# A change to a kernel

A Trainium2 kernel in Tile. Each change is traced through the code before it is run; then its result is given, and at the end why.

## The inputs

From the reference program:

~~~python
D_MODEL = 1024
BATCH = 1
SEQ = 256
DEPTH = 1
LRU_WIDTH = 512
LRU_BLOCKS = 8
LRU_BD = LRU_WIDTH // LRU_BLOCKS
LRU_C = 8.0
CONV_W = 4
DIFF_HEADS = 4
DIFF_HD = 64
DIFF_QBLK = 128
SWA_HEADS = 8
SWA_KV_HEADS = 2
SWA_GROUP = SWA_HEADS // SWA_KV_HEADS
SWA_HD = 64
WINDOW = 128
SWA_BLK = WINDOW
N_BRANCHES = 3
BRANCH_WIDTH = 512
REL_BUCKETS = 32
REL_MAX_DIST = 128
N_ATTN_HEADS = DIFF_HEADS + SWA_HEADS
N_EXPERTS = 32
TOP_K = 4
D_FF = 1024
SWIGLU_LIMIT = 7.0
SWIGLU_ALPHA = 1.702
MOE_BLK = 128
NORM_EPS = 1e-6
NEG_INF = -1e30
IN_SPLITS = (LRU_WIDTH, LRU_WIDTH,
             DIFF_HEADS * 2 * DIFF_HD, DIFF_HEADS * 2 * DIFF_HD, DIFF_HEADS * 2 * DIFF_HD,
             SWA_HEADS * SWA_HD, SWA_KV_HEADS * SWA_HD, SWA_KV_HEADS * SWA_HD,
             N_BRANCHES * D_MODEL)
IN_WIDTH = sum(IN_SPLITS)
MEM_LEN = 256
SSM_WIDTH = 512
SSM_GROUP = 16
SSM_GROUPS = SSM_WIDTH // SSM_GROUP
SSM_STATE = 64
DSA_HEADS = 8
DSA_HEAD_DIM = 64
IDX_HEADS = 4
IDX_DIM = 64
def setup_inputs(seed=0):
    out = dict(first_inputs(seed))
    for name, value in second_inputs(seed + 1).items():
        if name != "x":
            out[name + "_2"] = value
    return out
def setup_inputs(seed=0):
    import zlib
    import numpy as np
    out = dict(_drawn_inputs(seed))
    spreads = {}
    factors = {'norm_mix': 3.009,
     'lru_ba': 8.0,
     'lru_bx': 8.0,
     'diff_qnorm': 3.5,
     'diff_knorm': 8.0,
     'diff_subln': 3.221,
     'swa_qnorm': 6.079,
     'swa_knorm': 4.982,
     'swa_sinks': 5.72,
     'b1': 4.225,
     'b2': 5.015,
     'g_mem_2': 8.0,
     'lam_re_2': 200.0,
     'c_re_2': 175.616,
     'g_q_2': 30.292,
     'g_k_2': 28.281,
     'g_qm_2': 8.0,
     'g_km_2': 8.0,
     'b_expert_2': 34.092,
     'lam_im_2': 64.0,
     'log_dt_2': 64.0,
     'b_re_2': 64.0,
     'b_im_2': 64.0,
     'c_im_2': 64.0,
     'w_glu_2': 4.536,
     'g_ffn_2': 6.79,
     'b_group_2': 8.0}
    for name, (base, spread) in spreads.items():
        noise = np.random.default_rng([zlib.crc32(name.encode()), seed]).standard_normal(out[name].shape)
        drawn = base * np.exp(spread * noise) if base else spread * noise
        out[name] = jnp.asarray(drawn.astype(out[name].dtype))
    for name, factor in factors.items():
        out[name] = (out[name] * factor).astype(out[name].dtype)
    return out
~~~

## The kernel

This version passes the check below. Parts that the changes do not touch are left out, as marked.

~~~python
import math
from contextlib import ExitStack
import numpy as np
import concourse.bass as bass
import concourse.tile as tile
from concourse import mybir
from concourse._compat import with_exitstack
F32 = mybir.dt.float32
F32R = mybir.dt.float32r
BF = mybir.dt.bfloat16
I32 = mybir.dt.int32
AF = mybir.ActivationFunctionType
# ... lines 13 to 15 left out
PSUM = bass.MemoryType.PSUM
DRAM = bass.MemoryType.DRAM
EPS = 1e-6
NEG = -1e30
LN2_HI = 0.693359375
LN2_LO = -2.12194440e-4
RMAGIC = 12582912.0
TWO_PI = 2.0 * math.pi
# ... lines 24 to 31 stand in the diff
    sel4 = np.zeros((128, 4))
    for j in range(4):
        sel4[32 * j, j] = 1
    parts = {
        "ident": np.eye(128), "anti": np.eye(128)[::-1], "strict": i[:, None] < i[None, :],
        "iota256": np.broadcast_to(np.arange(256), (128, 256)), "inv": np.broadcast_to(inv, (128, 32)), "sel4": sel4,
# ... lines 38 to 49 left out
    return {k: np.asarray(v, np.float32) for k, v in parts.items()}, hot.reshape(33, 766).astype(np.float32)
# ... lines 51 to 54 left out
def on_all(v):
    v = np.asarray(v).reshape(1, -1)
    return np.broadcast_to(v, (128, v.shape[1]))
def lay_out(g):
    consts, hot = shape_constants()
    first = {"c": as_columns(g["c"]), "norm_mix": as_columns(g["norm_mix"]), "b_ada": as_columns(g["b_ada"]),
             **{n: v for n, v in consts.items() if n != "anti"}}
    def blocks(w):
# ... lines 63 to 73 left out
    second["lru_wa"] = blocks(g["lru_wa"])
    second["lru_wx"] = blocks(g["lru_wx"])
# ... lines 76 to 94 left out
    return {"first": first, "second": second, "route": route, "third": third, "ssm": ssm, "route2": route2}, hot
def packed(g):
# ... lines 97 to 99 left out
    for n, p in packs.items():
        o = 0
        for k, v in p.items():
            spans[k] = (n, o, v.shape[1])
            o += v.shape[1]
# ... lines 105 to 107 left out
def two_block_kernel(ctx: ExitStack, tc: tile.TileContext, A, spans, out, stop=None, dbg=None, only=None):
# ... lines 109 to 111 left out
    ctx.enter_context(tc.manual_schedule())
    stacks = []
    def new_stack():
        stacks.append(ExitStack())
        return stacks[-1]
    NRING = 2
    ring = ctx.enter_context(tc.tile_pool(name="ring", bufs=NRING))
    const = ctx.enter_context(tc.tile_pool(name="const", bufs=1))
    res = ctx.enter_context(tc.tile_pool(name="res", bufs=1))
    dram = ctx.enter_context(tc.tile_pool(name="dram", bufs=1, space=DRAM))
    rings = [[ring, NRING, 0, "ring"]]
    def chunk(parts):
        i = next((i for i, r in enumerate(rings) if r[2] < r[1]), None)
        if i is None:
            for r in rings:
                r[2] = 0
            i = 0
        rings[i][2] += 1
        w = rings[i][0].tile([128, 4096], F32, tag="w", name="w")
        for view, src in parts(w):
            nc.sync.dma_start(view, src)
        return w
    opened = {}
    def open_ring(name, n, side):
        opened[name] = new_stack()
        pool = opened[name].enter_context(tc.tile_pool(name=name, bufs=n, side=side, reuse_waits="tile"))
        rings.append([pool, n, 0, name])
    def close_ring(name):
        opened.pop(name).close()
        rings[:] = [r for r in rings if r[3] != name]
    def load_cols(mat, c0, n):
# ... lines 143 to 148 stand in the diff
        eng.dma_start(packs[name], A[name])
    def C(name, k=0, n=1):
        pack, o, m = spans[name]
        return packs[pack][:, o + k:o + k + n]
    def CW(name):
        pack, o, m = spans[name]
        return packs[pack][:, o:o + m]
    load_pack(const, "first", nc.sync)
    ident = CW("ident")
    def rsqrt(pool, y, ms, scale, tag):
        n = ms.shape[1]
# ... lines 160 to 163 left out
        for _ in range(3):
# ... lines 165 to 167 left out
    def expm1_small(pool, q, s, x, tag):
        shape = list(x.shape)
        n = pool.tile(shape, F32, tag=tag + "n", name=tag + "n")
        f = pool.tile(shape, F32, tag=tag + "f", name=tag + "f")
# ... lines 172 to 182 left out
    def exp_small(pool, y, x, tag):
        q = pool.tile(list(x.shape), F32, tag=tag + "q", name=tag + "q")
        s = pool.tile(list(x.shape), F32, tag=tag + "s", name=tag + "s")
        expm1_small(pool, q, s, x, tag)
        V.scalar_tensor_tensor(y, q, 1.0, s, op0=OP.add, op1=OP.mult)
    def split(hi, lo, x, eng=None, scale=1.0, src=None):
        act(hi, x, AF.Copy, scale=scale)
        if isinstance(scale, float) and scale == 1.0:
            (eng or V).tensor_tensor(lo, x, hi.bitcast(F32), OP.subtract)
        else:
            V.scalar_tensor_tensor(lo, x, scale, hi.bitcast(F32), op0=OP.mult, op1=OP.subtract)
    class Weights:
        def __init__(self, pool, depth, specs):
            self.pool, self.depth, self.n, self.ready = pool, depth, 0, []
            self.blocks = self.all_blocks(specs)
            for _ in range(depth):
# ... lines 199 to 207 stand in the diff
                return
            hi, lo = (self.pool.tile([128, 512], F32R, tag=n, name=n, bufs=self.depth)[:, 0:w.shape[1]] for n in ("whi", "wlo"))
            split(hi, lo, w, G)
            self.n += 1
            self.ready.append((hi, lo))
        def product(self, ps, lhs, nk, done):
            hi, lo = lhs
            p = {}
            for h in range(0, nk, 4):
                for t in range(2):
                    for kk in range(4):
                        whi, wlo = self.ready[0 if t else kk]
                        k, tk = h + kk, slice(128 * t, 128 * t + 128)
                        if k == 0:
                            p[t] = ps(whi.shape[1])
                        PE.matmul(p[t], hi[:, k, tk], whi, start=(k == 0), stop=False)
                        PE.matmul(p[t], hi[:, k, tk], wlo, start=False, stop=False)
                        PE.matmul(p[t], lo[:, k, tk], whi, start=False, stop=(k == nk - 1))
                        if t:
                            self.ready.pop(0)
                            self.more()
                    if h + 4 == nk:
                        done(t, p[t])
                    yield
    class Lanes:
        def __init__(self, n):
            self.lanes, self.left = [[] for _ in range(n + 1)], {}
        def add(self, lane, name, *streams):
            self.left[name] = self.left.get(name, 0) + len(streams)
            for st in streams:
                self.lanes[lane].append([name, st, 0])
        def quick(self, name, st):
            self.add(-1, name, st)
# ... lines 241 to 256 left out
        def until(self, *names):
            while any(self.left.get(n) for n in names):
                yield
        def run(self, main):
            for _ in main:
                self.advance()
    xres = res.tile([128, 2, 1024], F32)
    if only and "mixer1" not in only:
        S.dma_start(xres, A["x"].rearrange("o (t p) d -> p (o t) d", p=128))
# ... lines 266 to 286 left out
    def pj_tiles(ps, bufs):
        return lambda n: ps.tile([128, 512], F32, tag="pj", name="pg", bufs=bufs)[:, 0:n]
    def mixer1(cx):
        ps = cx.enter_context(tc.tile_pool(name="psA", bufs=2, space=PSUM))
        tail = cx.enter_context(tc.tile_pool(name="tailA", bufs=1))
        merged = tail.tile([128, 2, 1024], F32)
        hT = [tail.tile([128, 8, 256], F32R, name=f"hT{i}") for i in range(2)]
        gm_bc = tail.tile([128, 1024], F32)
        main = new_stack()
        pa = main.enter_context(tc.tile_pool(name="pa1", bufs=1, side="right"))
        bias_t = pa.tile([128, 12, 256], F32)
        with tc.tile_pool(name="t0", bufs=1, side="right") as t0:
# ... lines 299 to 305 left out
            S.dma_start(hot, A["hot"])
            rb = t0.tile([33, 12], F32)
            V.memset(rb, NEG)
            S.dma_start(rb[0:32, :], A["rel_bias"])
# ... lines 310 to 318 left out
            pg = ps.tile([128, 512], F32, tag="pj", name="pg", bufs=2)
# ... lines 320 to 342 left out
        pa = main.enter_context(tc.tile_pool(name="pa2", bufs=1, side="right"))
        sm = main.enter_context(tc.tile_pool(name="smA", bufs=2, side="right"))
        dqT, dkT = (merged[:, i, :].rearrange("p (a b) -> p a b", a=4) for i in range(2))
        dv = pa.tile([128, 2, 512], F32)
# ... lines 347 to 349 left out
        lru = pa.tile([128, 4 * 1024 + 12], F32)
        grg, xc, ti = (lru[:, 1024 * i:1024 * i + 1024].rearrange("p (a b) -> p a b", a=4) for i in range(3))
# ... lines 352 to 354 left out
        def pair(name, tag):
            o[name] = [pa.tile([128, 4, 256], F32R, tag=f"o{tag}{i}", name=f"o{tag}{i}") for i in range(2)]
        pair("diff", 0)
        pair("swa", 1)
        lanes = Lanes(5)
# ... lines 360 to 424 left out
        def head_norm(p, nh, dh, q):
            n = nh * dh
            sq = sm.tile([128, 512], F32, tag="hsq", name="hsq", bufs=1)
            act(sq[:, :n], p, AF.Square)
            ms = sm.tile([128, nh], F32, tag="hms", name="hms")
            V.tensor_reduce(ms, sq[:, :n].rearrange("p (h d) -> p h d", d=dh), AX.X, OP.add)
            rs = sm.tile([128, nh], F32, tag="hrs", name="hrs")
            rsqrt(sm, rs, ms, 1.0 / dh, "hr")
            V.tensor_tensor(q, p.rearrange("p (h d) -> p h d", d=dh), rs.unsqueeze(2).to_broadcast([128, nh, dh]), OP.mult)
# ... lines 434 to 440 left out
        def on_tm(name, t, p):
            if name in ("dq", "dk", "sq"):
                q = sm.tile([128, 512], F32, tag="hq", name="hq")
                raw = sm.tile([128, 512], F32, tag="hraw", name="hraw", bufs=1)
                act(raw, p, AF.Copy)
                p = raw
                if name == "sq":
                    qv = q.rearrange("p (g k d) -> p k g d", g=4, k=2)
                    sq = sm.tile([128, 512], F32, tag="hsq", name="hsq", bufs=1)
                    act(sq, p, AF.Square)
                    ms = sm.tile([128, 8], F32, tag="hms", name="hms")
                    V.tensor_reduce(ms, sq.rearrange("p (h d) -> p h d", d=64), AX.X, OP.add)
                    rs = sm.tile([128, 8], F32, tag="hrs", name="hrs")
                    rsqrt(sm, rs, ms, 1.0 / 64, "hr")
                    for k in range(2):
                        V.tensor_tensor(qv[:, k], p[:, 256 * k:256 * k + 256].rearrange("p (g d) -> p g d", d=64),
                                        rs[:, 4 * k:4 * k + 4].unsqueeze(2).to_broadcast([128, 4, 64]), OP.mult)
                else:
                    head_norm(p, 8, 64, q.rearrange("p (h d) -> p h d", d=64))
                dst, gain = {"dq": (dqT, gq[:, 0:1]), "dk": (dkT, CW("diff_knorm")), "sq": (sqT, gq[:, 1:2])}[name]
                lanes.quick(name, finish_heads(q, 4, dst, gain, t))
            elif name == "dv":
                act(dv[:, t, :], p, AF.Copy)
            elif name == "skv":
                act(sv[:, t, :], p[:, 128:256], AF.Copy)
                q = sm.tile([128, 512], F32, tag="hq", name="hq")
                head_norm(p[:, 0:128], 2, 64, q[:, 0:128].rearrange("p (h d) -> p h d", d=64))
                lanes.quick(name, finish_heads(q, 1, skT.unsqueeze(1), CW("swa_knorm"), t))
            elif name == "xr":
                q = sm.tile([128, 512], F32, tag="hq", name="hq")
                act(q, p, AF.Copy)
                lanes.quick(name, finish_heads(q, 4, xpad[:, :, 3:259], 1.0, t))
            elif name == "gr":
                q = sm.tile([128, 512], F32, tag="hq", name="hq")
                act(q, p, AF.Square)
                V.tensor_scalar(q, q, 0.044715, 1.0, op0=OP.mult, op1=OP.add)
                V.tensor_tensor(q, q, p, OP.mult)
                act(q, q, AF.Tanh, scale=math.sqrt(2.0 / math.pi))
                V.scalar_tensor_tensor(q, q, 1.0, p, op0=OP.add, op1=OP.mult)
                lanes.quick(name, finish_heads(q, 4, grg, 1.0, t))
        def diff_stream(hp, b):
            yield from lanes.until("dq", "dk")
            W = 128 * (b + 1)
# ... lines 484 to 500 left out
            for a in range(2):
                V.tensor_scalar(s_[:, 1, a, :W], s_[:, 1, a, :W], rl[:, 1, a:a + 1], None, op0=OP.mult)
                V.scalar_tensor_tensor(s_[:, 0, a, :W], s_[:, 0, a, :W], rl[:, 0, a:a + 1], s_[:, 1, a, :W], op0=OP.mult, op1=OP.add)
# ... lines 504 to 509 left out
            act(aT[:, :, :b + 1, :], pt[:, :, :b + 1, :], AF.Copy)
            yield
            po = ps.tile([128, 2, 128], F32, tag="o", name="po")
            for a in range(2):
                for kt in range(b + 1):
                    PE.matmul(po[:, a, :], aT[:, a, kt, :], dv[:, kt, 128 * (2 * hp + a):128 * (2 * hp + a) + 128],
                              start=(kt == 0), stop=(kt == b))
            on = sm.tile([128, 256], F32, tag="on", name="on")
            act(on, po.rearrange("p a d -> p (a d)"), AF.Copy)
            head_norm(on, 2, 128, on.rearrange("p (h d) -> p h d", d=128))
# ... lines 520 to 523 left out
            split(*(x[:, 2 * hp:2 * hp + 2, 128 * b:128 * b + 128] for x in o["diff"]), pt, scale=gq[:, 2:3])
        def swa_stream(gp, b):
            yield from lanes.until("sq", "skv")
            W = 128 * (b + 1)
            sc = [ps.tile([128, 2, 256], F32, tag="sc", name="sc") for _ in range(2)]
            for a in range(2):
                for kv in range(2):
                    PE.matmul(sc[kv][:, a, :W], sqT[64 * kv:64 * kv + 64, 2 * gp + a, 128 * b:128 * b + 128],
                              skT[64 * kv:64 * kv + 64, :W], start=True, stop=True)
            s_ = sm.tile([128, 2, 2, 256], F32, tag="s", name="s")
            mx = sm.tile([128, 2, 2], F32, tag="mx", name="mx")
            for kv in range(2):
                h0 = 4 + 4 * kv + 2 * gp
                V.tensor_tensor(s_[:, kv, :, :W], sc[kv][:, :, :W], bias_t[:, h0:h0 + 2, 256 - W:256], OP.add)
                V.tensor_reduce(mx[:, kv, :], s_[:, kv, :, :W], AX.X, OP.max)
            sink = CW("swa_sinks").rearrange("p (k g) -> p k g", k=2)[:, :, 2 * gp:2 * gp + 2]
# ... lines 540 to 545 left out
            for kv in range(2):
                for a in range(2):
                    act(s_[:, kv, a, :W], s_[:, kv, a, :W], AF.Exp, bias=mx[:, kv, a:a + 1], accum_out=l[:, kv, a:a + 1])
# ... lines 549 to 551 left out
            for kv in range(2):
                for a in range(2):
                    V.tensor_scalar(s_[:, kv, a, :W], s_[:, kv, a, :W], rl[:, kv, a:a + 1], None, op0=OP.mult)
            yield 3
            aTs = []
            for a in range(2):
                pt = ps.tile([128, 2, 2, 128], F32, tag="tp", name="tpa")
                for kv in range(2):
                    for kt in range(b + 1):
                        PE.transpose(pt[:, kv, kt, :], s_[:, kv, a, 128 * kt:128 * kt + 128], ident)
                aT = sm.tile([128, 2, 2, 128], F32, tag="aT", name="aT", bufs=4)
                act(aT[:, :, :b + 1, :], pt[:, :, :b + 1, :], AF.Copy)
                aTs.append(aT)
            yield
            po = ps.tile([128, 2, 128], F32, tag="o", name="po")
            for a in range(2):
                for kt in range(b + 1):
                    for kv in range(2):
                        PE.matmul(po[64 * kv:64 * kv + 64, a, :], sv[:, kt, 64 * kv:64 * kv + 64], aTs[a][:, kv, kt, :],
                                  start=(kt == 0), stop=(kt == b))
            split(*(x[:, 2 * gp:2 * gp + 2, 128 * b:128 * b + 128] for x in o["swa"]), po)
            yield
        def lru_stream():
            yield from lanes.until("xr", "gr")
            wa = CW("lru_wa").rearrange("p (a b) -> p a b", a=4)
            wx = CW("lru_wx").rearrange("p (a b) -> p a b", a=4)
            cw = CW("conv_w")
            ta = xpad[:, :, 0:256]
            for i in range(4):
                V.tensor_scalar(xc[:, i, :], xpad[:, i, 3:259], cw[:, 12 + i:13 + i], CW("conv_b")[:, i:i + 1], op0=OP.mult, op1=OP.add)
                for tap in range(3):
                    V.scalar_tensor_tensor(xc[:, i, :], xpad[:, i, tap:tap + 256], cw[:, 4 * tap + i:4 * tap + i + 1],
                                           xc[:, i, :], op0=OP.mult, op1=OP.add)
                if i % 2:
                    yield
            for i in range(4):
                p = ps.tile([128, 2, 256], F32, tag="sc", name="sc")
                PE.matmul(p[:, 0, :], wa[:, i, :], xc[:, i, :], start=True, stop=True)
                PE.matmul(p[:, 1, :], wx[:, i, :], xc[:, i, :], start=True, stop=True)
                act(ta[:, i, :], p[:, 0, :], AF.Tanh, scale=0.5, bias=hb[:, i:i + 1])
                act(ti[:, i, :], p[:, 1, :], AF.Tanh, scale=0.5, bias=hb[:, 4 + i:5 + i])
                act(ta[:, i, :], ta[:, i, :], AF.Tanh, scale=sp[:, i:i + 1], bias=sp[:, i:i + 1])
                V.scalar_tensor_tensor(ti[:, i, :], ti[:, i, :], 1.0, xc[:, i, :], op0=OP.add, op1=OP.mult)
                if i % 2:
                    yield
            V.tensor_scalar(xc, ta, 1.0, None, op0=OP.add)
            V.reciprocal(xc, xc)
            act(ta, ta, AF.Sqrt)
            V.tensor_tensor(ti, ti, xc, OP.mult)
            V.tensor_scalar(xc, xc, 2.0, -1.0, op0=OP.mult, op1=OP.add)
            yield
            V.tensor_tensor(ti, ti, ta, OP.mult)
            for i in range(4):
                V.tensor_tensor_scan(ta[:, i, :], xc[:, i, :], ti[:, i, :], 0.0, op0=OP.mult, op1=OP.add)
            yield
# ... lines 607 to 628 stand in the diff
            return W.product(pj, hT, 8, lambda t, p: act(tg[n, dc][:, t, :], p, AF.Tanh, scale=0.5))
        def branch(n, dc, first):
            def done(t, p):
                g, mv = tg[n, dc][:, t, :], merged[:, t, 512 * dc:512 * dc + 512]
                if first:
                    V.scalar_tensor_tensor(mv, g, 1.0, p, op0=OP.add, op1=OP.mult)
                else:
                    V.scalar_tensor_tensor(g, g, 1.0, p, op0=OP.add, op1=OP.mult)
# ... lines 637 to 666 stand in the diff
                for k in range(4):
                    PE.matmul(p[:, 128 * k:128 * k + 128], mc[:, 16 + 4 * hf + k:17 + 4 * hf + k].to_broadcast([128, 128]),
                              ident, start=True, stop=True)
                act(gm_bc[:, 512 * hf:512 * hf + 512], p, AF.Copy)
        lanes.run(main1())
# ... lines 672 to 682 stand in the diff
                xv, mv = (x[:, t, 512 * dc:512 * dc + 512] for x in (xres, merged))
                V.tensor_tensor(mv, p, gm_bc[:, 512 * dc:512 * dc + 512], OP.mult)
                V.scalar_tensor_tensor(xv, mv, 0.5, xv, op0=OP.mult, op1=OP.add)
            for _ in W.product(pj, hT, 8, done):
                pass
# ... lines 688 to 690 left out
        cx.close()
# ... lines 692 to 705 left out
    def slots(pool, psp, sel, tag):
# ... lines 707 to 712 left out
        p = psp.tile([128, 2, 32], F32, tag="pj", name=tag + "pp")
# ... lines 714 to 719 left out
        p = psp.tile([1, 32], F32, tag="pj", name=tag + "pn")
# ... lines 721 to 725 left out
    def split3(pool, h, tag):
        parts = []
        for i in range(3):
            b = pool.tile([128, 2, 1024], BF, name=f"{tag}{i}")
            for t in range(2):
                act(b[:, t, :], h[:, t, :], AF.Copy)
                if i < 2:
                    V.tensor_tensor(h[:, t, :], h[:, t, :], b[:, t, :], OP.subtract)
            parts.append(b)
        return parts
    def route_logits(psp, tmp, hT, w, n, bias, lg):
        pl = psp.tile([128, 256], F32, tag="pj", name="pl")
        m = 32 if n == 32 else n
        if n == 32:
            for k in range(8):
                j = k % 4
                PE.matmul(pl[32 * j:32 * j + 32, :], w[:, k, :], hT[:, k, :], start=(k < 4), stop=(k >= 4))
            ls = tmp.tile([128, 256], F32, name="rls")
            V.tensor_copy(ls, pl)
            p = psp.tile([128, 2, 32], F32, tag="pj", name="pl2")
            for t in range(2):
                PE.matmul(p[:, t, :], ls[:, 128 * t:128 * t + 128], CW("stack32"), start=True, stop=True)
        else:
            for k in range(8):
                PE.matmul(pl[0:n, :], w[:, k, :], hT[:, k, :], start=(k == 0), stop=(k == 7))
            ls = tmp.tile([64, 256], F32, name="rls")
            V.tensor_copy(ls[0:n, :], pl[0:n, :])
            p = psp.tile([128, 2, n], F32, tag="pj", name="pl2")
# ... lines 754 to 760 left out
    def expert_phase(cx, name, hb, wt, pos, cnt, m0, mx, rest, loads, n_up, w2_rows, up_part, glu, up_shape, t_bufs, first, between=None):
        pso = cx.enter_context(tc.tile_pool(name="psO" + name, bufs=1, space=PSUM))
        psm = cx.enter_context(tc.tile_pool(name="psM" + name, bufs=1, space=PSUM))
        mt = cx.enter_context(tc.tile_pool(name="mt" + name, bufs=1, side="right"))
        acc = [[pso.tile([128, 512], F32, name=f"acc{j}{t}") for t in range(2)] for j in range(2)]
        first(acc, mt)
# ... lines 767 to 775 left out
        def gather(oh, xg, m, tag):
# ... lines 777 to 782 left out
            act(xg, pg, AF.Copy)
        def weights_T(woh, wT, m=128, tag="t"):
# ... lines 785 to 787 left out
            act(wT[0:m], pt[0:m], AF.Copy)
# ... lines 789 to 818 left out
        class Extra:
# ... lines 820 to 833 left out
            def finish(self, py):
                ys = mt.tile([128, 1024], F32, tag="xy", name="ysx")
                collect(ys, 0, py, self.m)
                combine(self.wT, ys, self.m)
# ... lines 838 to 929 left out
    def setup_experts1():
# ... lines 931 to 936 left out
        pr = E1["route"].enter_context(tc.tile_pool(name="pr", bufs=1, side="right"))
# ... lines 938 to 943 left out
    def experts1(cx):
        pm, pr, b1p, sel96 = (E1[n] for n in ("pm", "pr", "b1p", "sel96"))
        cx.push(E1["stack"].pop_all())
        with tc.tile_pool(name="psR", bufs=4, space=PSUM) as psr, E1["route"]:
# ... lines 948 to 960 left out
                    p = psr.tile([128, 512], F32, tag="pj", name="pbc")
# ... lines 962 to 990 left out
            pT = psr.tile([32, 2, 128], F32, tag="pj", name="pwt")
# ... lines 992 to 1008 left out
        def up_part(ab, xg, w, q, m):
            nt, nb = 128 // m, m // 32
            for kk in range(2):
                k = 2 * q + kk
                for b in range(nb):
                    for j in range(nt):
                        c0 = 512 * (nb * j + b)
                        PE.matmul(ab[m * j:m * j + m, 512 * b:512 * b + 512], xg[:, k, :], w[:, kk, c0:c0 + 512], start=(k == 0), stop=False)
        def glu(mt, ab, g, e, m):
            nt, nb = 128 // m, m // 32
            for b in range(nb):
                for j in range(nt):
                    c0 = 512 * (nb * j + b)
# ... lines 1022 to 1031 left out
        def first(acc, mt):
# ... lines 1033 to 1046 left out
        for _ in prep[0]:
# ... lines 1048 to 1082 left out
        def tile(self, shape, dt=F32, tag=None, name=None):
            n = int(np.prod(shape[1:]))
            v = self.ap[:, self.o:self.o + n]
            self.o += n
            if dt != F32:
                v = v.bitcast(dt)
            if len(shape) == 3:
                v = v.rearrange("p (a b) -> p a b", a=shape[1])
            return v
    def prepare2(bank):
# ... lines 1093 to 1136 left out
        for c in range(4):
# ... lines 1138 to 1144 left out
            else:
                sq, q = memx[:, 0, 0:512], memx[:, 0, 512:1024]
# ... lines 1147 to 1254 left out
    def mixer2(cx):
        if "stack" not in M2:
            with tc.tile_pool(name="psp", bufs=1, space=PSUM) as psp:
                for _ in prepare2(lambda tag: psp.tile([128, 512], F32, tag=tag, name=tag)):
                    pass
        kmT, vm, rt, cmax, decay, BT, tab = (M2[n] for n in ("kmT", "vm", "rt", "cmax", "decay", "BT", "tab"))
        ps = cx.enter_context(tc.tile_pool(name="psC", bufs=2, space=PSUM))
        main = new_stack()
        pa = main.enter_context(tc.tile_pool(name="pc1", bufs=1, side="right"))
        load_pack(pa, "third", S)
        hT = [pa.tile([128, 8, 256], F32R, name=f"hU{i}") for i in range(2)]
        gqm = pa.tile([128, 1], F32)
        gq4 = pa.tile([128, 1], F32)
        V.memset(gq4, 0.25)
        V.tensor_scalar(gqm, CW("g_qm_2"), 128.0 ** -0.5, None, op0=OP.mult)
        cneg = CW("c_im_2")
        V.tensor_scalar(cneg, cneg, -1.0, None, op0=OP.mult)
        def head_norm(p, nh, dh, q):
            n = nh * dh
            sq = sm.tile([128, 512], F32, tag="hsq", name="hsq", bufs=1)
            act(sq[:, :n], p, AF.Square)
            ms = sm.tile([128, nh], F32, tag="hms", name="hms")
            V.tensor_reduce(ms, sq[:, :n].rearrange("p (h d) -> p h d", d=dh), AX.X, OP.add)
            rs = sm.tile([128, nh], F32, tag="hrs", name="hrs")
            rsqrt(sm, rs, ms, 1.0 / dh, "hr")
            V.tensor_tensor(q, p.rearrange("p (h d) -> p h d", d=dh), rs.unsqueeze(2).to_broadcast([128, nh, dh]), OP.mult)
        with tc.tile_pool(name="t1", bufs=1, side="right") as t1:
# ... lines 1282 to 1285 left out
            transpose_feats(ps, xhat, lambda k, i_: split(hT[0][:, k, :], hT[1][:, k, :], i_, scale=CW("g_mix_2")[:, k:k + 1]))
        if stop == "pre2":
            dump(hT, kmT, vm, rt, cmax, decay, BT)
            return True
        pa = main.enter_context(tc.tile_pool(name="pc2", bufs=1, side="right"))
        sm = main.enter_context(tc.tile_pool(name="smC", bufs=2, side="right"))
        merged = xres
        kT = pa.tile([128, 1, 256], F32)
        qiT = pa.tile([128, 3, 256], F32)
# ... lines 1295 to 1297 left out
        uT = pa.tile([128, 4, 256], F32)
        wglu = tab[:, 0:4].rearrange("p a b c -> p a (b c)")
        o, heads_T = {}, {}
        lanes = Lanes(3)
        def pair(name):
            o[name] = [pa.tile([128, 4, 256], F32R, tag=f"oo{i}", name=f"oo{i}", bufs=2) for i in range(2)]
        def rope(dst, src, nh, kind, t):
            cs_, sn_ = (rt[:, kind, t, i, :].unsqueeze(1).to_broadcast([128, nh, 64]) for i in range(2))
            y = hv(sm.tile([128, 512], F32, tag="hsq", name="ry", bufs=1))[:, :nh]
            for h in range(2):
                V.tensor_tensor(y[:, :, 32 * h:32 * h + 32], src[:, :, 32 - 32 * h:64 - 32 * h], sn_[:, :, 32 * h:32 * h + 32], OP.mult)
            V.tensor_tensor(dst, src, cs_, OP.mult)
            V.tensor_tensor(dst, dst, y, OP.add)
        def finish(q, nt, dst, gain, t):
            yield 2
            p = ps.tile([128, 4, 128], F32, tag="tp", name="tpq")
            for i in range(nt):
                PE.transpose(p[:, i, :], q[:, 128 * i:128 * i + 128], ident)
            act(dst[:, :, 128 * t:128 * t + 128], p[:, :nt, :], AF.Copy, scale=gain)
        def hv(ap):
            return ap.rearrange("p (h d) -> p h d", d=64)
# ... lines 1319 to 1346 stand in the diff
            for i in range(2):
                for j in range(2):
                    PE.matmul(sc[j][:, i, :], qiT[64 * j:64 * j + 64, i, 128 * t:128 * t + 128], qiT[64 * j:64 * j + 64, 2, :],
                              start=True, stop=True)
            s_ = sm.tile([128, 2, 2, 256], F32, tag="s", name="s")
# ... lines 1352 to 1377 left out
        def turn(s_):
            out_ = []
            for a in range(2):
# ... lines 1381 to 1385 left out
                act(aT, pt, AF.Copy)
                out_.append(aT)
            return out_
        def dsa_stream(ip, t):
            yield from lanes.until("t:q")
            sc = [ps.tile([128, 2, 256], F32, tag="sc", name="sc") for _ in range(2)]
            for a in range(2):
                for j in range(2):
                    PE.matmul(sc[j][:, a, :], heads_T["q"][64 * j:64 * j + 64, 2 * ip + a, 128 * t:128 * t + 128], kT[64 * j:64 * j + 64, 0, :],
# ... lines 1395 to 1409 left out
            split(*(x[:, 2 * ip:2 * ip + 2, 128 * t:128 * t + 128] for x in o["dsa"]), po)
            yield
        def mem_stream(t):
            yield from lanes.until("t:qm")
            sc = [ps.tile([128, 2, 256], F32, tag="sc", name="sc") for _ in range(2)]
            s_ = sm.tile([128, 2, 2, 256], F32, tag="s", name="s")
            mx = sm.tile([128, 2, 2], F32, tag="mx", name="mx")
            for j in range(2):
                for a in range(2):
                    PE.matmul(sc[j][:, a, :], heads_T["qm"][:, 2 * a + j, 128 * t:128 * t + 128], kmT[:, 2 * a + j, :], start=True, stop=True)
                V.tensor_reduce(mx[:, j, :], sc[j], AX.X, OP.max, negate=True)
            soft((sc, s_), mx)
            lanes.left["qm"] -= 1
# ... lines 1423 to 1431 left out
            split(*(x[:, :, 128 * t:128 * t + 128] for x in o["mem"]), po)
            yield
        def ssm_stream(ut):
            yield from lanes.until("t:u")
            py = ps.tile([128, 256], F32, tag="py", name="py", bufs=1)
            for i in range(4):
# ... lines 1438 to 1440 left out
                for c in range(2):
                    PE.matmul(bu[:, c, :], BT[32 * i:32 * i + 32, ut, c, :], uT[32 * i:32 * i + 32, ut, :], start=True, stop=True)
# ... lines 1443 to 1465 left out
            y = uT[:, ut, :]
# ... lines 1467 to 1473 left out
            if ut == 1:
                S.dma_start(wglu, A["w_glu_2"][0].rearrange("(k p) f -> p k f", p=128))
        def glu_stream():
            tt = [sm.tile([128, 2, 256], F32, tag="m1", name="gt") for i in range(2)]
            yield 3
            for i in range(4):
                p = ps.tile([128, 2, 256], F32, tag="sc", name="pgl")[:, 0]
                for k in range(4):
                    PE.matmul(p, wglu[:, k, 128 * i:128 * i + 128], uT[:, k, :], start=(k == 0), stop=(k == 3))
                act(tt[i // 2][:, i % 2], p, AF.Tanh, scale=0.25)
                yield
            pair("ssm")
            for i in range(4):
                g = tt[i // 2][:, i % 2]
                V.scalar_tensor_tensor(g, g, 1.0, uT[:, i, :], op0=OP.add, op1=OP.mult)
                split(*(x[:, i, :] for x in o["ssm"]), g, scale=gq4)
        w_in = A["w_in_2"][0]
        tg = {}
# ... lines 1492 to 1506 stand in the diff
            return W.product(pj, hT, 8, lambda t, p: act(tg[n, dc][:, t, :], p, AF.Tanh, scale=0.5))
        def branch(n, dc, first):
            def done(t, p):
                g, mv = tg[n, dc][:, t, :], merged[:, t, 512 * dc:512 * dc + 512]
                if first:
                    V.scalar_tensor_tensor(mv, g, 1.0, p, op0=OP.add, op1=OP.mult)
                else:
                    V.scalar_tensor_tensor(g, g, 1.0, p, op0=OP.add, op1=OP.mult)
# ... lines 1515 to 1526 stand in the diff
                        yield from lanes.until("qm")
                    yield from W.product(pj, hT, 8, lambda t, p: on_tm(name, t, p))
                    if name == "u":
                        lanes.add(2, "ssm", *(ssm_stream(ut) for ut in range(4)), glu_stream())
                        lanes.add(0, "idx", *(index_stream(t) for t in range(2)))
                    elif name == "qm":
                        pair("mem")
                        lanes.left["qm"] = 2
                        lanes.add(1, "mem", *(mem_stream(t) for t in range(2)))
                    elif name == "q":
                        pair("dsa")
                        lanes.add(0, "dsa", *(dsa_stream(ip, t) for t in range(2) for ip in range(2)))
# ... lines 1539 to 1554 stand in the diff
                V.scalar_tensor_tensor(xres[:, t, 512 * dc:512 * dc + 512], p, 0.5, xin[:, t, 512 * dc:512 * dc + 512],
                                       op0=OP.mult, op1=OP.add)
            for _ in W.product(pj, mT, 8, done):
                pass
        if stop == "x3":
            dump(xres)
            return True
        cx.close()
# ... lines 1563 to 1565 left out
    def setup_experts2():
        E2["stack"], E2["route"] = new_stack(), new_stack()
        pm = E2["stack"].enter_context(tc.tile_pool(name="pn", bufs=1, side="right"))
        pr = E2["route"].enter_context(tc.tile_pool(name="pq", bufs=1, side="right"))
        load_pack(pr, "route2", G)
        gbc = pr.tile([128, 1024], F32)
        base = A["g_ffn_2"]
        G.dma_start(gbc, bass.AP(tensor=base.tensor, offset=base.offset, ap=[[0, 128], [1, 1024]]))
        E2.update(pm=pm, pr=pr, gbc=gbc)
    def experts2(cx):
# ... lines 1576 to 1580 left out
        cx.push(E2["stack"].pop_all())
        with tc.tile_pool(name="psS", bufs=4, space=PSUM) as psr, E2["route"]:
# ... lines 1583 to 1587 left out
            def evac(k, o_, i_):
                if k % 2:
                    act(o_, i_, AF.Copy)
# ... lines 1591 to 1600 left out
            gate = pr.tile([128, 2], F32)
            ge = pr.tile([128, 2, 4], F32)
            for t in range(2):
                act(ge[:, t, :], gl[:, t, 0:4], AF.Exp, bias=nm[:, t:t + 1], accum_out=gate[:, t:t + 1])
            V.reciprocal(gate, gate)
# ... lines 1606 to 1619 left out
            V.scalar_tensor_tensor(sw, sw, 0.5, gate, op0=OP.mult, op1=OP.mult)
# ... lines 1621 to 1623 left out
        def loads(e):
            for q in range(2):
                w = chunk(lambda w: [(w.rearrange("p (k g f) -> p k g f", k=4, g=2)[:, :, i, :],
                                      A[nm][0][e][512 * q:512 * q + 512, :].rearrange("(k p) f -> p k f", p=128))
                                     for i, nm in enumerate(("w_gate_2", "w_up_2"))])
                yield w.rearrange("p (k g f) -> p k g f", k=4, g=2)
            w = chunk(lambda w: [(w.rearrange("p (k f) -> p k f", k=4), A["w_down_2"][0][e].rearrange("(k p) f -> p k f", p=128))])
# ... lines 1631 to 1644 left out
        def first(acc, mt):
# ... lines 1646 to 1650 left out
        acc, mt, _ = expert_phase(cx, "2", hb, wt, pos, cnt, 32, 32, (64, (64, 64), 128, (128, 64), (192, 64)),
                               loads, 2, 512, up_part, glu, [128, 512], 2, first)
# ... lines 1653 to 1667 left out
_OUTS = [((1, 256, 1024), 'float32')]
def kernel(**inputs):
# ... lines 1670 to 1678 left out
    shape, dtype = _OUTS[0]
# ... lines 1680 to 1684 left out
~~~

## The check

Each version is built for the chip and then run in the instruction-level simulator with its race detector on. The run must end, and the outputs must be finite and agree with the reference within bounds. A version can fail by a data race, a semaphore race, a deadlock, NaN or inf, wrong values, a read of memory that it has not written, or a refusal by the build. The simulator fills memory that was never written with NaN and refuses most reads of bytes that still belong to an earlier tile. Tile gives a tile its slot at its first write; tiles of one tag take their slots in the order in which the code first writes them, while other ready work may be reordered; a deadlock over slots is found when the kernel is built.

## Change 1, to the kernel above

~~~diff
--- before.py
+++ after.py
@@ -24,8 +24,10 @@
 PI_1 = 6.28125
 PI_2 = float(np.float32(TWO_PI - PI_1))
 PI_3 = float(np.float32(TWO_PI - PI_1 - PI_2))
-PLAN2 = [("head", "idx"), ("head", "u"), ("head", "qm"), ("gate", 2, 0), ("head", "q"), ("gate", 2, 1), ("up", 2, 0), ("up", 2, 1),
-         ("gate", 1, 0), ("gate", 1, 1), ("up", 1, 0), ("up", 1, 1), ("gate", 0, 0), ("gate", 0, 1), ("up", 0, 0), ("up", 0, 1)]
+PLAN1 = [("head", n) for n in ("dq", "dk", "dv", "sq", "skv", "xr", "gr")]
+PLAN1 += [("gate", 1, 0), ("gate", 1, 1), ("up", 1), ("gate", 2, 0), ("gate", 2, 1), ("up", 2), ("gate", 0, 0), ("gate", 0, 1), ("up", 0)]
+PLAN2 = [("head", "idx"), ("head", "u"), ("head", "qm"), ("gate", 2, 0), ("head", "q"), ("gate", 2, 1), ("up", 2),
+         ("gate", 1, 0), ("gate", 1, 1), ("up", 1), ("gate", 0, 0), ("gate", 0, 1), ("up", 0)]
 def shape_constants():
     i = np.arange(128)
     inv = (1.0 / (np.float32(10000.0) ** (np.arange(0, 64, 2, dtype=np.float32) / np.float32(64)))).astype(np.float32)
@@ -143,6 +145,12 @@
         kt = mat.shape[0] // 128
         return chunk(lambda w: [(w[:, 0:kt * n].rearrange("p (k f) -> p k f", k=kt),
                                  mat[:, c0:c0 + n].rearrange("(k p) f -> p k f", p=128))])[:, 0:kt * n].rearrange("p (k f) -> p k f", k=kt)
+    def column_blocks(mat, c0, n):
+        w = load_cols(mat, c0, n)
+        return [w[:, k, :] for k in range(w.shape[1])]
+    def row_blocks(parts):
+        w = chunk(lambda w: parts(w.rearrange("p (k f) -> p k f", k=4))).rearrange("p (k f) -> p k f", k=4)
+        return [w[:, k, 512 * dc:512 * dc + 512] for dc in range(2) for k in range(4)]
     packs = {}
     def load_pack(pool, name, eng):
         packs[name] = pool.tile(list(A[name].shape), F32, name=name)
@@ -199,9 +207,7 @@
                 self.more()
         def all_blocks(self, specs):
             for load in specs:
-                w = load()
-                for k in range(w.shape[1]):
-                    yield w[:, k, :]
+                yield from load()
         def more(self):
             w = next(self.blocks, None)
             if w is None:
@@ -607,22 +613,20 @@
             V.scalar_tensor_tensor(ti, ta, 0.5, grg, op0=OP.mult, op1=OP.mult)
         w_in, w_b = A["w_in"][0], A["w_branch"][0]
         tg = {}
-        def branch_rows(n, dc):
-            c0 = 512 * dc
+        def up_rows(v, n):
             if n == 2:
-                def parts(w):
-                    v = w[:, 0:2048].rearrange("p (k f) -> p k f", k=4)
-                    return [(v[64 * kv:64 * kv + 64], w_b[2][256 * kv:256 * kv + 256, c0:c0 + 512].rearrange("(k p) f -> p k f", p=64))
-                            for kv in range(2)]
-                return chunk(parts)[:, 0:2048].rearrange("p (k f) -> p k f", k=4)
-            return load_cols(w_b[n], c0, 512)
+                return [(v[64 * kv:64 * kv + 64], w_b[2][256 * kv:256 * kv + 256, :].rearrange("(k p) f -> p k f", p=64)) for kv in range(2)]
+            return [(v, w_b[n].rearrange("(k p) f -> p k f", p=128))]
         pj = pj_tiles(ps, 2)
-        order = [(1, 0), (2, 0), (1, 1), (2, 1), (0, 0), (0, 1)]
-        heads = (("dq", 1024, 512), ("dk", 1536, 512), ("dv", 2048, 512), ("sq", 2560, 512), ("skv", 3072, 256), ("xr", 0, 512), ("gr", 512, 512))
-        specs = [lambda c0=c0, n=n: load_cols(w_in, c0, n) for _, c0, n in heads]
-        for i in range(0, 6, 2):
-            specs += [lambda n=n, dc=dc: load_cols(w_in, 3328 + 1024 * n + 512 * dc, 512) for n, dc in order[i:i + 2]]
-            specs += [lambda n=n, dc=dc: branch_rows(n, dc) for n, dc in order[i:i + 2]]
+        heads = {"dq": (1024, 512), "dk": (1536, 512), "dv": (2048, 512), "sq": (2560, 512), "skv": (3072, 256), "xr": (0, 512), "gr": (512, 512)}
+        specs = []
+        for what, *at in PLAN1:
+            if what == "head":
+                specs.append(lambda c0=heads[at[0]][0], n=heads[at[0]][1]: column_blocks(w_in, c0, n))
+            elif what == "gate":
+                specs.append(lambda n=at[0], dc=at[1]: column_blocks(w_in, 3328 + 1024 * n + 512 * dc, 512))
+            else:
+                specs.append(lambda n=at[0]: row_blocks(lambda v: up_rows(v, n)))
         W = Weights(pa, 8, specs)
         def gate(n, dc):
             tg[n, dc] = pa.tile([128, 2, 512], F32, tag="tg", name="tg", bufs=2)
@@ -637,30 +641,31 @@
                     V.tensor_tensor(mv, mv, g, OP.add)
             return W.product(pj, o[("lru", "diff", "swa")[n]], 4, done)
         def main1():
-            for name, c0, n in heads:
-                yield from W.product(pj, hT, 8, lambda t, p: on_tm(name, t, p))
-                if name == "dv":
-                    yield
-                    for hp in range(2):
-                        lanes.add(hp, "diff", *(diff_stream(hp, b) for b in (1, 0)))
-                elif name == "skv":
-                    yield
-                    for gp in range(2):
-                        lanes.add(gp, "swa", *(swa_stream(gp, b) for b in (1, 0)))
-                elif name == "gr":
-                    yield
-                    lanes.add(2, "lru", lru_stream())
-            for i in range(0, 6, 2):
-                if i == 4:
-                    yield from lanes.until("lru")
-                    pair("lru", 0)
-                    for t in range(2):
-                        split(*(x[:, :, 128 * t:128 * t + 128] for x in o["lru"]), ti[:, :, 128 * t:128 * t + 128])
-                for n, dc in order[i:i + 2]:
-                    yield from gate(n, dc)
-                for n, dc in order[i:i + 2]:
+            first = True
+            for what, *at in PLAN1:
+                if what == "gate":
+                    yield from gate(*at)
+                elif what == "up":
+                    n, = at
                     yield from lanes.until(("lru", "diff", "swa")[n])
-                    yield from branch(n, dc, n == 1)
+                    if n == 0:
+                        pair("lru", 0)
+                        for t in range(2):
+                            split(*(x[:, :, 128 * t:128 * t + 128] for x in o["lru"]), ti[:, :, 128 * t:128 * t + 128])
+                    for dc in range(2):
+                        yield from branch(n, dc, first)
+                    first = False
+                else:
+                    name, = at
+                    yield from W.product(pj, hT, 8, lambda t, p: on_tm(name, t, p))
+                    if name == "dv":
+                        for hp in range(2):
+                            lanes.add(hp, "diff", *(diff_stream(hp, b) for b in (1, 0)))
+                    elif name == "skv":
+                        for gp in range(2):
+                            lanes.add(gp, "swa", *(swa_stream(gp, b) for b in (1, 0)))
+                    elif name == "gr":
+                        lanes.add(2, "lru", lru_stream())
             yield from lanes.until("ada")
             for hf in range(2):
                 p = ps.tile([128, 512], F32, tag="tp", name="pgm")
@@ -672,11 +677,12 @@
         if stop == "att":
             return True
         V.scalar_tensor_tensor(gn, mc[:, 32:40], 1.0, CW("norm_ffn"), op0=OP.add, op1=OP.mult)
+        blocks = [column_blocks(A["w_out"][0], 512 * dc, 512) for dc in range(2)]
+        tail_w = cx.enter_context(tc.tile_pool(name="tailAw", bufs=1))
+        W = Weights(tail_w, 5, [lambda b=b: b for b in blocks])
         main.close()
         open_ring("ring2a", 4, "right")
         setup_experts1()
-        tail_w = cx.enter_context(tc.tile_pool(name="tailAw", bufs=1))
-        W = Weights(tail_w, 5, [lambda dc=dc: load_cols(A["w_out"][0], 512 * dc, 512) for dc in range(2)])
         transpose_feats(ps, merged, lambda k, i_: split(hT[0][:, k, :], hT[1][:, k, :], i_))
         for dc in range(2):
             def done(t, p):
@@ -1319,28 +1325,31 @@
         def on_tm(name, t, p):
             q = sm.tile([128, 512], F32, tag="hq", name="hq")
             if name == "idx":
+                act(q[:, 0:320], p[:, 128:448], AF.Copy)
+                act(q[:, 384:448], p[:, 0:64], AF.Copy)
                 act(vd[:, t, :], p[:, 64:128], AF.Copy)
                 act(wis[:, t, :], p[:, 448:452], AF.Copy, scale=0.0625)
-                rope(hv(q[:, 0:320]), hv(p[:, 128:448]), 5, 0, t)
+                rope(hv(q[:, 0:320]), hv(q[:, 0:320]), 5, 0, t)
                 V.tensor_copy(q[:, 320:384], q[:, 256:320])
-                lanes.quick("t:" + name, finish(q, 3, qiT, 1.0, t))
-                head_norm(p[:, 0:64], 1, 64, hv(q[:, 384:448]))
+                lanes.quick("t:idx", finish(q, 3, qiT, 1.0, t))
+                head_norm(q[:, 384:448], 1, 64, hv(q[:, 384:448]))
                 rope(hv(q[:, 384:448]), hv(q[:, 384:448]), 1, 2, t)
                 V.tensor_copy(q[:, 448:512], q[:, 384:448])
-                lanes.quick("t:" + name, finish(q[:, 384:512], 1, kT, 1.0, t))
-            elif name == "u":
-                act(q, p, AF.Copy)
-                lanes.quick("t:" + name, finish(q, 4, uT, 1.0, t))
+                lanes.quick("t:idx", finish(q[:, 384:512], 1, kT, 1.0, t))
+                return
+            act(q, p, AF.Copy)
+            if name == "u":
+                lanes.quick("t:u", finish(q, 4, uT, 1.0, t))
+                return
+            if t == 0:
+                heads_T[name] = pa.tile([128, 4, 256], F32, tag="heads", name="heads")
+            if name == "q":
+                head_norm(q, 8, 64, hv(q))
+                rope(hv(q), hv(q), 8, 1, t)
+                lanes.quick("t:q", finish(q, 4, heads_T[name], 0.125, t))
             else:
-                if t == 0:
-                    heads_T[name] = pa.tile([128, 4, 256], F32, tag="heads", name="heads")
-                if name == "q":
-                    head_norm(p, 8, 64, hv(q))
-                    rope(hv(q), hv(q), 8, 1, t)
-                    lanes.quick("t:" + name, finish(q, 4, heads_T[name], 0.125, t))
-                else:
-                    head_norm(p, 4, 128, q.rearrange("p (h d) -> p h d", d=128))
-                    lanes.quick("t:" + name, finish(q, 4, heads_T[name], gqm, t))
+                head_norm(q, 4, 128, q.rearrange("p (h d) -> p h d", d=128))
+                lanes.quick("t:qm", finish(q, 4, heads_T[name], gqm, t))
         def index_stream(t):
             yield from lanes.until("t:idx")
             sc = [ps.tile([128, 2, 256], F32, tag="sc", name="sc") for _ in range(2)]
@@ -1492,15 +1501,14 @@
         pj = pj_tiles(ps, 2)
         names = ("ssm", "dsa", "mem")
         heads = {"idx": (1024, 452), "u": (0, 512), "qm": (1476, 512), "q": (512, 512)}
-        plan = PLAN2
         specs = []
-        for what, *at in plan:
+        for what, *at in PLAN2:
             if what == "head":
-                specs.append(lambda c0=heads[at[0]][0], n=heads[at[0]][1]: load_cols(w_in, c0, n))
+                specs.append(lambda c0=heads[at[0]][0], n=heads[at[0]][1]: column_blocks(w_in, c0, n))
             elif what == "gate":
-                specs.append(lambda n=at[0], dc=at[1]: load_cols(w_in, 1988 + 1024 * n + 512 * dc, 512))
+                specs.append(lambda n=at[0], dc=at[1]: column_blocks(w_in, 1988 + 1024 * n + 512 * dc, 512))
             else:
-                specs.append(lambda n=at[0], dc=at[1]: load_cols(A[f"w_up_{names[n]}_2"][0], 512 * dc, 512))
+                specs.append(lambda n=at[0]: row_blocks(lambda v: [(v, A[f"w_up_{names[n]}_2"][0].rearrange("(k p) f -> p k f", p=128))]))
         W = Weights(pa, 5, specs)
         def gate(n, dc):
             tg[n, dc] = pa.tile([128, 2, 512], F32, tag="tg", name="tg", bufs=2)
@@ -1515,12 +1523,15 @@
                     V.tensor_tensor(mv, mv, g, OP.add)
             return W.product(pj, o[names[n]], 4, done)
         def main3():
-            for what, *at in plan:
+            first = True
+            for what, *at in PLAN2:
                 if what == "gate":
                     yield from gate(*at)
                 elif what == "up":
                     yield from lanes.until(names[at[0]])
-                    yield from branch(*at, at[0] == 2)
+                    for dc in range(2):
+                        yield from branch(at[0], dc, first)
+                    first = False
                 else:
                     name, = at
                     if name == "q":
@@ -1539,16 +1550,17 @@
         lanes.run(main3())
         if stop == "att2":
             return True
+        blocks = [column_blocks(A["w_out_2"][0], 512 * dc, 512) for dc in range(2)]
         M2.pop("stack").close()
         tail = new_stack()
         tl = tail.enter_context(tc.tile_pool(name="tailC", bufs=1))
+        W = Weights(tl, 5, [lambda b=b: b for b in blocks])
         mT = [tl.tile([128, 8, 256], F32R, name=f"mT{i}") for i in range(2)]
         xin = tl.tile([128, 2, 1024], F32)
         G.dma_start(xin, x2)
         main.close()
         open_ring("ring3a", 4, "right")
         setup_experts2()
-        W = Weights(tl, 5, [lambda dc=dc: load_cols(A["w_out_2"][0], 512 * dc, 512) for dc in range(2)])
         transpose_feats(ps, merged, lambda k, i_: split(mT[0][:, k, :], mT[1][:, k, :], i_))
         for dc in range(2):
             def done(t, p):
~~~

### Trace

1. The diff, hunk by hunk.
 - Plans: `PLAN1` is new, and `PLAN2` merges each pair of "up" entries.
 - Loaders: `column_blocks` and `row_blocks` are new. The second fills one ring tile as [128, 4, 1024].
 - `Weights.all_blocks`: now `yield from load()`.
 - mixer1 specs: built from `PLAN1`; `up_rows` replaces `branch_rows`.
 - `main1`: walks `PLAN1`, with three bare yields gone and a new gate/branch order. It touches `tg`, `o0`/`o1`, `merged`.
 - mixer1 tail: both `w_out` chunks, the pool `tailAw` and its `Weights` move ahead of `main.close()`.
 - mixer2 `on_tm`: PSUM is copied to `q` first, then normed and roped in place.
 - mixer2 specs, `main3`, tail: merged "up"; chunks and `W` are made earlier.

2. `row_blocks` shapes. 4 × 1024 = 4096 floats, exactly a ring tile. `w_b[n].rearrange("(k p) f -> p k f", p=128)` is [128,4,1024]. For n = 2, each half `v[64*kv:64*kv+64]` is [64,4,1024] against 256 rows with p=64, also [64,4,1024]. Both halves together write all 128 partitions. The blocks come out dc 0, k 0..3, then dc 1, k 0..3.

3. Does consumption match? `product` with nk = 4 uses `self.ready[0..3]` at t = 0 and pops them at t = 1. Call dc = 0 takes the first four blocks and dc = 1 the next four. A gate takes eight in order of k. Specs and `main1` both walk `PLAN1`, so the order agrees from "dq" through the middle ("up", 1) to ("up", 0). At depth 8 or 5 there are always four ready. Lambda defaults bind `n`, `c0` and `dc` at definition. This closes.

4. Does the new order in `main1` overwrite live data? `dqT, dkT` are views of `merged`, and the first branch (n = 1) writes `merged`. `yield from lanes.until(("lru", "diff", "swa")[n])` comes before it, so the reads by the diff streams are already traced and Tile orders the write after them. `pair("lru", 0)` reuses the tags of "diff", which ("up", 1) has finished reading by then. `first` is True only for n = 1.

5. `tg` has two buffers. Gates (1,0) and (1,1) fill both, and ("up", 1) reads both before gate (2,0) writes again. The removed yields only shifted the lanes: `swa_stream` still begins with `lanes.until("sq", "skv")`, and both t of `skv` were registered in `on_tm` before `product` ended. Closed.

6. mixer2 `on_tm`, in place. `act(q[:, 0:320], p[:, 128:448], AF.Copy)` writes five heads, and `act(q[:, 384:448], p[:, 0:64], AF.Copy)` writes the key. `rope` with dst = src first puts the swapped products in `y`, then multiplies `q` elementwise and adds `y`, so the swap reads the unmodified source. `q[:, 320:384]` and `q[:, 448:512]` are written by `tensor_copy` before the deferred transposes read them. `head_norm(q, 8, 64, hv(q))` squares into `sq`, then scales elementwise at equal positions. ScalarE reading PSUM and writing SBUF is legal. Closed.

7. mixer2 tail. `tailC` was already open while `main` was open, and its `whi`/`wlo` tags were already part of that pool. Moving `W` earlier adds no bytes to the pool. The chunks come from `chunk`, and the lists are returned by `lambda b=b: b`. Closed.

8. mixer1 tail: what was open when `tailAw` was entered? Before, `main.close()` freed pa1, pa2 and smA first. Now `tail_w = cx.enter_context(tc.tile_pool(name="tailAw", bufs=1))` and `W = Weights(tail_w, 5, ...)` precede it. `Weights` writes five `whi` and five `wlo` at once: 10 × 2048 = 20480 bytes per partition, beside everything in `main`. Does that fit?

9. Sum per partition, printed tiles first.
 - ring: 2 × 16384 = 32768. `xres`: 8192.
 - tailA: `merged` 8192, two `hT` 16384, `gm_bc` 4096 = 28672.
 - pa1: `bias_t` 12 × 256 × 4 = 12288.
 - pa2: `dv` 4096; `lru` 4108 × 4 = 16432; pairs with tags o0 and o1, 4 × 4096 = 16384; `Weights` of depth 8, 8 × 2 × 2048 = 32768; `tg` 2 × 4096 = 8192. Total 77872.
 - smA: `hsq` 2048, `hraw` 2048, `hq` 4096, `s` 8192, `on` 2048, `aT` 4 × 2048 = 8192. Total 26624.
 Sum: 81920 + 77872 + 26624 = 186416.

10. Further tiles whose declarations are left out but whose sizes follow from use. `sqT` is indexed as four 256-column planes, 4096. `skT` is 256 columns, 1024. `sv` is two planes of 128, 1024. `lru_wa` and `lru_wx` are 4 × 128 columns each, because `wa[:, i, :]` is a stationary operand giving 128 output partitions: 4096 together. The "first" pack holds at least ident 128, strict 128, iota256 256, inv 32, sel4 4 and stack32 32 columns, plus the columns of c, norm_mix and b_ada (8 + 8 + 48): 644 × 4 = 2576. That adds 12816, for 199232 bytes before small tiles.

11. The limit. The Trainium skill's SBUF page gives 224 KiB per partition less 16 KiB of descriptor scratch, about 208 KiB = 212992 bytes. The old layout at 199232 leaves 13760 for the unseen small tiles, so it can fit. The new layout is 199232 + 20480 = 219712, which is 6720 over before statistics, remaining constants and padding.

12. Does an assumption carry the excess? Dropping `sqT`, `skT` and `sv` entirely, as if they were views of other tiles, gives 213568, still 576 over. Could `main` already have released its space? Its pools were entered on `main`, the only close is `main.close()`, and it now stands after `Weights(tail_w, ...)`. The last reads of these tiles being past does not shrink the pools, whose regions belong to them until they close. `tailAw` takes the default side and `main` sits on the right, so the two regions would have to cross. Exactly how the builder places pools is not printed; this is the remaining doubt.

13. Any other order hazard from that move? The two `w_out` chunks fill ring slots whose earlier readers, the splits of `PLAN1` blocks, are all already issued. The first chunk is split by `W`'s initial five blocks and later by `product`. No printed line between them takes another chunk; the body of `setup_experts1` is partly left out.

14. Weighing. Plans, block order, shapes and in-place norms all close. The one fault is space: `tailAw`'s 20480 bytes now coexist with all of mixer1's `main` pools, about 6.6 KiB or more beyond the partition. It is independent of schedule and would be met while building, before any simulation. The forecast is a refusal by the build for lack of SBUF space.

Verdict before the run: the build refuses it (chance of passing: 17 in 100).

### Result

The version was refused by the build.

~~~text
ValueError: Not enough space for pool "tailAw" with 20 kb per partition, max_allocated=0 in MemoryType.SB. There was 0.53125 kb per partition left
  Pool allocated at kernel.py:681
  line 1694, in kernel: two_block_kernel(tc, aps, spans, out)
~~~

## Trying a fix

Steps 8 to 11 and 14 found this fault: the 20 kb asked for are the ten `whi`/`wlo` slots of "tailAw", 20480 bytes, and only 0.53125 kb remain beside `main`. The pool must be entered after `main.close()`; `blocks` can stay early, since it uses only the ring.

~~~diff
--- before.py
+++ after.py
@@ -679,7 +679,7 @@
         V.scalar_tensor_tensor(gn, mc[:, 32:40], 1.0, CW("norm_ffn"), op0=OP.add, op1=OP.mult)
         blocks = [column_blocks(A["w_out"][0], 512 * dc, 512) for dc in range(2)]
+        main.close()
         tail_w = cx.enter_context(tc.tile_pool(name="tailAw", bufs=1))
         W = Weights(tail_w, 5, [lambda b=b: b for b in blocks])
-        main.close()
         open_ring("ring2a", 4, "right")
         setup_experts1()
~~~

Closing `main` frees more than 100 KB before "tailAw" takes 20480 bytes, and the pools open beside it afterwards are those of the version that passed. The first chunk is split before `setup_experts1` can ask for a ring slot. In mixer2 the `W` tags were already in `tailC`, so its total is unchanged. What remains is a fault that the refusal hid, in the new plan order or the early ring chunks; that looks unlikely. Chance of passing: 82 in 100.

The patched version passed the check.

The pass confirms that the pool fits once `main` is closed; the patched version was not run on a chip. The patch cures the fault and keeps the early `w_out` loads, giving up only the splits before the close. "The first chunk is split before `setup_experts1`" is false: depth 5 splits five of its eight blocks. The old place after `setup_experts1()` would also have freed `main` first.

## Why change 1 failed

The deciding rule is the message's: a pool must fit in what the open pools leave. That their tiles have had their last reads does not help, because the code gives the space back only at `main.close()`. The kernel before the change entered the same `tailAw`, with the same depth of five, and was protected by its earlier `main.close()`.

On a chip. The build refuses this version, so no program exists and nothing reaches a chip.

The trace in hindsight. The forecast was right. Steps 8 to 11 decided it, by placing `tailAw` beside the open `main` pools; the recounted sums 186416, 199232 and 219712 all hold. Step 10 rests on sizes inferred for tiles whose declarations are left out, and the pass of the patched version settles the closing doubt of step 12 as far as the case needs it. If the limit is the 212992 bytes that the trace took from the Trainium skill's SBUF page, 544 bytes left means 212448 in use. Step 10's total then missed 13216 bytes, and the shortfall is 19936 bytes where the trace gave 6720 as a minimum. The trace named no second fault, and the patched version showed none.

To carry over. When a change moves a pool's creation across the close of other pools, add up per partition everything open at the new place, counting each tag's buffers, and treat a closed pool's space as free only after its `close()` line.
